# A change to a kernel

A Trainium2 kernel in Tile for eight cores. Each change is traced through the code before it is run; then its result is given, and at the end why.

## The inputs

From the reference program:

~~~python
D_MODEL = 1024
BATCH = 1
SEQ = 1024
DEPTH = 1
D_ATT = D_MODEL // 2
D_SSM = D_MODEL - D_ATT
HEAD_DIM = 64
ATT_HEADS = D_ATT // HEAD_DIM
ATT_KV_HEADS = 2
GQA = ATT_HEADS // ATT_KV_HEADS
KV_DIM = ATT_KV_HEADS * HEAD_DIM
L_CMP = 32
CMP_STRIDE = 16
L_SLC = 64
TOP_N = 8
WIN = 256
QBLK = 128
FORCE_SCORE = 1.0e4
NEG_INF = -1.0e30
SSM_HEAD_DIM = 64
SSM_HEADS = D_SSM // SSM_HEAD_DIM
SSM_GROUPS = 2
HEADS_PER_GROUP = SSM_HEADS // SSM_GROUPS
D_STATE = 128
CONV_W = 4
SSD_CHUNK = 128
D_CONV = D_SSM + 2 * SSM_GROUPS * D_STATE
N_EGROUPS = 4
EXPERTS_PER_GROUP = 4
N_EXPERTS = N_EGROUPS * EXPERTS_PER_GROUP
TOP_K_INNER = 2
D_EXPERT = 256
SPLIT_SIZES = (D_ATT, KV_DIM, KV_DIM, KV_DIM, KV_DIM, KV_DIM, KV_DIM, ATT_HEADS * 3, D_SSM, D_CONV, SSM_HEADS)
D_IN = sum(SPLIT_SIZES)
EPS = 1e-6
kernel_name = "nsa_ssd_hymba_hiermoe_trunk"
~~~

The reference program's inputs, by name, type and shape, before any split over the cores:

~~~text
x: bfloat16 [1, 1024, 1024]
attn_norm_w: bfloat16 [1, 1024]
w_in: bfloat16 [1, 1024, 2848]
q_norm_w: bfloat16 [1, 64]
k_norm_w: bfloat16 [1, 3, 64]
cmp_pe: bfloat16 [1, 2, 32, 64]
cmp_w1: bfloat16 [1, 2, 2048, 64]
cmp_w2: bfloat16 [1, 2, 64, 64]
attn_out_norm_w: bfloat16 [1, 512]
conv_w: bfloat16 [1, 4, 1024]
conv_b: bfloat16 [1, 1024]
dt_bias: bfloat16 [1, 8]
A_log: bfloat16 [1, 8]
D_skip: bfloat16 [1, 8]
ssm_norm_w: bfloat16 [1, 512]
w_out: bfloat16 [1, 1024, 1024]
ffn_norm_w: bfloat16 [1, 1024]
router_g_w: bfloat16 [1, 1024, 4]
router_g_b: bfloat16 [1, 4]
router_e_w: bfloat16 [1, 1024, 16]
router_e_b: bfloat16 [1, 16]
w_gate: bfloat16 [1, 16, 1024, 256]
w_up: bfloat16 [1, 16, 1024, 256]
w_down: bfloat16 [1, 16, 256, 1024]
~~~

## The kernel

This version passes the check below. Parts that the changes do not touch are left out, as marked.

~~~python
import numpy as np
from concourse import mybir
import concourse.bass as bass
F32 = mybir.dt.float32
BF = mybir.dt.bfloat16
H = mybir.dt.float16
AF = mybir.ActivationFunctionType
ALU = mybir.AluOpType
AX = mybir.AxisListType
GROUPS = [list(range(8))]
EPS = 1e-6
NEG = -60000.0
def input_shard_spec():
    ax = ("core_a", "core_b", "hbm")
    return {
        "w_gate": (None, ax, None, None),
        "w_up": (None, ax, None, None),
        "w_down": (None, ax, None, None),
    }
def _tables():
    slopes = np.exp2(-8.0 * (np.arange(8) + 1) / 8).astype(np.float32)
    p = np.arange(128)
# ... lines 23 to 62 left out
    st[:, 256:768] = np.tile(Mc.T, (1, 4))
    st[:, 768:896] = Wm
    st[:, 896:1408] = np.tile(Wm.T, (1, 4))
# ... lines 66 to 72 left out
def kernel(tc, ins, outs):
    nc = tc.nc
    V, S, G, T, SP = nc.vector, nc.scalar, nc.gpsimd, nc.tensor, nc.sync
# ... lines 76 to 80 left out
    with es:
        P0 = es.enter_context(tc.tile_pool(name="p0", bufs=1))
        pw = es.enter_context(tc.tile_pool(name="pw", bufs=2, space=bass.MemoryType.PSUM))
        pt = es.enter_context(tc.tile_pool(name="pt", bufs=1, space=bass.MemoryType.PSUM))
        pm = es.enter_context(tc.tile_pool(name="pm", bufs=1, space=bass.MemoryType.PSUM))
        px = es.enter_context(tc.tile_pool(name="px", bufs=2, space=bass.MemoryType.PSUM))
        po = es.enter_context(tc.tile_pool(name="po", bufs=2, space=bass.MemoryType.PSUM))
        es2 = es.enter_context(ExitStack())
        P1 = es2.enter_context(tc.tile_pool(name="p1", bufs=1))
        SC = es2.enter_context(tc.tile_pool(name="sc", bufs=2))
        es3 = ExitStack()
        PA = es3.enter_context(tc.tile_pool(name="pa", bufs=1, side="right"))
        cur = [P1]
        def sb(shape, dt, name, pool=None):
            return (pool or cur[0]).tile(shape, dt, name=name)
        def psw():
            return pw.tile([128, 512], F32, name="psw", tag="w")
        def pst():
            return pt.tile([128, 1024], H, name="pst", tag="t")
        def psm():
            return pm.tile([128, 512], F32, name="psm", tag="m")
        def psmt():
            return pm.tile([128, 1024], H, name="psmt", tag="m")
        def psx():
            return px.tile([128, 512], F32, name="psx", tag="x")
        def psxt():
            return px.tile([128, 1024], H, name="psxt", tag="x")
        def pso():
            return po.tile([128, 512], F32, name="pso", tag="o")
        def mm(out, l, r, start, stop, skip=False):
            return T.matmul(out, l, r, start=start, stop=stop, skip_group_check=skip)
# ... lines 112 to 114 left out
        xt = sb([128, 1024], BF, "xt", P0)
# ... lines 116 to 123 left out
        W = sb([128, 8, 2848], BF, "W", PA)
# ... lines 125 to 137 left out
        KAs = sb([128, 8, 2, 128], H, "KAs")
        KAw = sb([128, 3, 2, 128], H, "KAw")
        KAo = sb([128, 2, 128], H, "KAo")
        QA = [sb([128, 4, 128], H, f"QA{g}") for g in range(2)]
        QAw = [sb([128, 4, 128], H, f"QAw{g}") for g in range(2)]
        mnd = [sb([128, 8, 105], H, f"mnd{i}") for i in range(2)]
# ... lines 144 to 154 left out
        for lo, hi in ((1816, 2200), (2200, 2584), (2584, 2840)):
# ... lines 156 to 172 left out
        KW = sb([128, 10, 514], H, "KW")
        G.memset(KW[:, 0:2, :], 0.0)
        ident = st[:, 0:128]
# ... lines 176 to 183 left out
        rs_n = [0]
        def rstd(ssq, n, rows, cols):
            rs_n[0] += 1
            t = sb([rows, cols], F32, f"rs{rs_n[0]}")
            V.tensor_scalar(t[:], ssq, 1.0 / n, EPS, ALU.mult, ALU.add)
            r = sb([rows, cols], F32, f"rr{rs_n[0]}")
            G.tensor_tensor(r[:], t[:], mhalf[0:rows, 0:cols], ALU.pow)
            return r
        def acc(ka, tile_ap):
            return (
                lambda g: ka[:, g, :],
                lambda g: tile_ap[:, g * 128:(g + 1) * 128],
                lambda g: tile_ap[:, 256 + g * 65:321 + g * 65],
                lambda g: tile_ap[:, 386 + g * 64:450 + g * 64],
            )
        mallw = sb([128, 8], F32, "mallw")
        malls = sb([128, 8], F32, "malls")
        m3 = sb([128, 8, 3], F32, "m3")
        def wm(h):
            g, hh = h // 4, h % 4
            ps = psx()
            mm(ps[:, 0:256], QAw[g][:, hh, :], KAw[:, 0:2, g, :], True, False, True)
            mm(ps[:, 256:384], QAw[g][:, hh, :], KAw[:, 2, g, :], False, False, True)
            mm(ps[:, 0:128], ident, Wm, False, False, True)
            mm(ps[:, 256:384], ident, Mc, False, True, True)
            V.tensor_reduce(mallw[:, h:h + 1], ps[:, 0:384], AX.X, ALU.max)
        def sel_units(g):
            def own():
                ps = psx()
                for hh in range(4):
                    mm(ps[:, hh * 128:(hh + 1) * 128], QA[g][:, hh, :], KAo[:, g, :], hh == 0, False, True)
                    mm(ps[:, hh * 128:(hh + 1) * 128], ident, Mc, False, hh == 3, True)
                V.tensor_reduce(m3[:, 4 * g:4 * g + 4, 2], ps[:].rearrange("p (h t) -> p h t", h=4), AX.X, ALU.max)
            def unit(hh, hf):
                ps = psx()
                mm(ps[:], QA[g][:, hh, :], KAs[:, 4 * hf:4 * hf + 4, g, :], True, True)
                V.tensor_reduce(m3[:, 4 * g + hh, hf:hf + 1], ps[:], AX.X, ALU.max)
            return [own] + [lambda hh=hh, hf=hf: unit(hh, hf) for hh in range(4) for hf in range(2)]
        def sel_max_done(g):
            V.tensor_reduce(malls[:, 4 * g:4 * g + 4], m3[:, 4 * g:4 * g + 4, :], AX.X, ALU.max)
        def put_max(Qa, mall, md, g):
            V.tensor_scalar(md[:, 4 * g:4 * g + 4, 96], mall[:, 4 * g:4 * g + 4], -1.0, None, ALU.mult)
            mf = md[:].rearrange("p h s -> p (h s)")
            ps = pst()
            for hh in range(4):
                h = 4 * g + hh
                T.transpose(ps[0:104, hh * 128:(hh + 1) * 128], mf[:, h * 104:h * 104 + 104], ident)
            S.copy(Qa[g][96:104], ps[96:104, 0:512].rearrange("p (h t) -> p h t", h=4))
        def steps(Qa, slots, mask_k, g):
            O = []
            pTs = {}
            def score(si):
                ka, kb = slots[si][0:2]
                p2 = psw()
                mk = mask_k.get(si)
                mm(p2[:], ka(g), Qa[g][:], True, False)
                mm(p2[:], kb(g), QB[:, 4 * g:4 * g + 4, :], False, mk is None)
                if mk is not None:
                    mm(p2[:], ident, mk, False, True)
                pTs[si] = SC.tile([128, 4, 128], H, name="pT", tag="pT", bufs=4)
                S.activation(pTs[si][:].rearrange("p h t -> p (h t)"), p2[:], AF.Exp)
            def value(si):
                if si == 0:
                    O.append(pso())
                vv, vl = slots[si][2:4]
                for hh in range(4):
                    mm(O[0][:, hh * 65:hh * 65 + 65], pTs[si][:, hh, :], vv(g), si == 0 and hh == 0, False, True)
                    mm(O[0][:, hh * 65:hh * 65 + 64], pTs[si][:, hh, :], vl(g), False, si == len(slots) - 1 and hh == 3, True)
            n = len(slots)
            out = [lambda: score(0)]
            for si in range(n):
                if si + 1 < n:
                    out.append(lambda si=si: score(si + 1))
                out.append(lambda si=si: value(si))
            def norm(nm, gi, first=False):
                cf = sb([128, 4], F32, f"cf{nm}{g}")
                ov = O[0][:, 0:260].rearrange("p (h e) -> p h e", e=65)
                V.reciprocal(cf[:], ov[:, :, 64])
                V.tensor_tensor(cf[:], cf[:], gt[:, 4 * g:4 * g + 4, gi], ALU.mult)
                tmp = SC.tile([128, 4, 64], F32, name="otmp", tag="otmp")
                if first:
                    return V.tensor_tensor(oat[:, 4 * g:4 * g + 4, :], ov[:, :, 0:64], cf[:].unsqueeze(2).to_broadcast([128, 4, 64]), ALU.mult)
                V.tensor_tensor(tmp[:], ov[:, :, 0:64], cf[:].unsqueeze(2).to_broadcast([128, 4, 64]), ALU.mult)
                V.tensor_add(oat[:, 4 * g:4 * g + 4, :], oat[:, 4 * g:4 * g + 4, :], tmp[:])
            return out, norm
        def merge(a, b):
            i = j = 0
            while i < len(a) or j < len(b):
                if j >= len(b) or (i < len(a) and i * len(b) <= j * len(a)):
                    a[i]()
                    i += 1
                else:
                    b[j]()
                    j += 1
        with tc.manual_schedule(engines={mybir.EngineType.PE}):
            wrm = sb([128, 512], H, "wrm", PA)
            V.memset(wrm[:], 0.0)
            pwm = psm()
            for i in range(26):
                mm(pwm[:], wrm[:, 0:128], wrm[:], i == 0, False)
            uT = sb([128, 2, 8, 148], H, "uT", PA)
            def n1(xin, rows, nm):
                sq = SC.tile([128, 1024], BF, name="sq", tag="big")
                ss = sb([rows, 1], F32, "ss" + nm)
                S.activation(sq[0:rows, :], xin, AF.Square, accum_out=ss[:])
                u = SC.tile([128, 1024], F32, name="u32", tag="big2")
                V.tensor_tensor(u[0:rows, :], xin, nw[0:rows, :], ALU.mult)
                return u, rstd(ss[:], 1024, rows, 1)
            def n2h(u, r, rows):
                uh = SC.tile([128, 1024], H, name="uh", tag="uh")
                S.activation(uh[0:rows, :], u[0:rows, :], AF.Copy, scale=r[:, 0:1])
                return uh
            def n2l(u, r, rows, uh):
                ul = SC.tile([128, 1024], H, name="ul", tag="ul")
                V.scalar_tensor_tensor(ul[0:rows, :], u[0:rows, :], r[:, 0:1], uh[0:rows, :], ALU.mult, ALU.subtract)
                return ul
            def uT_own(i, t):
                ps = psxt()
                for k in range(8):
                    T.transpose(ps[:, k * 128:(k + 1) * 128], t[:, k * 128:(k + 1) * 128], ident)
                (V.tensor_copy if i == 0 else S.copy)(uT[:, i, :, 3:131], ps[:].rearrange("p (k t) -> p k t", k=8))
            def uT_halo(i, t):
                ps = psxt()
                for k in range(8):
                    T.transpose(ps[:, k * 20:k * 20 + 19], t[0:19, k * 128:(k + 1) * 128], ident[0:19, 0:19])
                pv = ps[:, 0:160].rearrange("p (k t) -> p k t", k=8)
                V.tensor_copy(uT[:, i, :, 0:3], pv[:, :, 0:3])
                V.tensor_copy(uT[:, i, :, 131:147], pv[:, :, 3:19])
            uo, ro = n1(xt[:], 128, "o")
            uhalo, rhalo = n1(xh[:], 19, "h")
            psk = psw()
            oh = n2h(uo, ro, 128)
            uT_own(0, oh)
# ... lines 317 to 329 left out
            sqk = SC.tile([128, 512], F32, name="sqk", tag="big")
# ... lines 331 to 333 left out
            kn = SC.tile([128, 4, 64], F32, name="kn", tag="kn")
            V.tensor_tensor(kn[:].rearrange("p (s g) d -> p s g d", s=2), kv4[:, :, 0:2, :], qkw[:, 128:256].rearrange("p (s d) -> p s d", s=2).unsqueeze(2).to_broadcast([128, 2, 2, 64]), ALU.mult)
            rk = rstd(ss[:, 8:12], 64, 128, 4)
            pp = px.tile([128, 1024], BF, name="ppe", tag="x")
# ... lines 338 to 350 left out
            def kcbuild(kv):
                for g in range(2):
                    for hf in range(2):
                        src = kc32[kv][:, g, 16 * hf:16 * hf + 128].rearrange("p (n l) -> p l n", l=16)
                        dh = kcb[kv][:, 16 * hf:16 * hf + 16, 8 * g:8 * g + 8]
                        (S.copy if kv else V.tensor_copy)(dh, src)
                        V.tensor_sub(kcb[kv][:, 16 * hf:16 * hf + 16, 16 + 8 * g:24 + 8 * g], src, dh)
# ... lines 358 to 360 left out
            def qmm(i):
                for k in range(8):
                    mm(psq[:], uT[:, i, k, 3:131], W[:, k, 0:512], k == 0 and i == 0, k == 7 and i == 1)
            qmm(0)
            knw = SC.tile([128, 4, 64], F32, name="knw", tag="kn")
# ... lines 366 to 403 left out
            KS = sb([128, 8, 514], H, "KS")
            def ag_k(dst, pay, stm):
                with tc.collective(replica_groups=GROUPS, shared_outs=[dst], sems=1, stream=stm) as cc:
                    inc = cc.remote_dma_broadcast_einops(dst, pay[:], remote_sem=cc.sems[0], repeat="R p f -> S p R f")
                    cc.wait_inc(cc.sems[0], inc, acquire=[dst])
            ag_k(KW[:, 2:10, :], payw, "kw")
            KL = sb([128, 2, 514], H, "KL")
# ... lines 411 to 429 left out
            sqq = SC.tile([128, 512], F32, name="sqq", tag="big")
# ... lines 431 to 435 left out
            qn = SC.tile([128, 8, 64], F32, name="qn", tag="qn")
# ... lines 437 to 444 left out
            def xbc(grp):
                ps = psw()
                first, last = True, grp[-1]
                for a, ii in enumerate(grp):
                    for k in range(8):
                        for i in range(2):
                            mm(ps[:, a * 131:(a + 1) * 131], W[:, k, 1816 + 128 * ii:1944 + 128 * ii], uT[:, i, k, 0:131], first, ii == last and k == 7 and i == 1, True)
                            first = False
                S.copy(xc[:, grp[0]:last + 1, :], ps[:, 0:131 * len(grp)].rearrange("p (a t) -> p a t", t=131))
            def conv_m(grp):
                V.tensor_scalar(xc[:, grp[0]:grp[-1] + 1, 0:3], xc[:, grp[0]:grp[-1] + 1, 0:3], tab[:, 56:57], None, ALU.mult)
                for ii in grp:
                    S.activation(xa[:, ii, :], xc[:, ii, 0:128], AF.Identity, bias=cw[:, 4, ii:ii + 1], scale=cw[:, 0, ii:ii + 1])
            def conv_v(grp):
                for j in range(1, 4):
                    for ii in grp:
                        V.scalar_tensor_tensor(xa[:, ii, :], xc[:, ii, j:j + 128], cw[:, j, ii:ii + 1], xa[:, ii, :], ALU.mult, ALU.add)
            def conv_g(lo):
                V.tensor_scalar(xc[:, lo:lo + 2, 0:3], xc[:, lo:lo + 2, 0:3], tab[:, 56:57], None, ALU.mult)
                ctmp = SC.tile([128, 2, 128], F32, name="ctmp", tag="ctmp", bufs=1)
                for j in range(4):
                    wj = cw[:, j, lo:lo + 2].unsqueeze(2).to_broadcast([128, 2, 128])
                    G.tensor_tensor((ctmp if j else xa[:, lo:lo + 2])[:], xc[:, lo:lo + 2, j:j + 128], wj, ALU.mult)
                    G.tensor_tensor(xa[:, lo:lo + 2], xa[:, lo:lo + 2], cw[:, 4, lo:lo + 2].unsqueeze(2).to_broadcast([128, 2, 128]) if j == 0 else ctmp[:], ALU.add)
# ... lines 469 to 484 left out
            kcg = sb([128, 8, 48], H, "kcg")
            with tc.collective(replica_groups=GROUPS, shared_outs=[kcg[:]], sems=1, stream="c1") as cc:
                inc = cc.remote_dma_broadcast_einops(kcg[:], pc[:], remote_sem=cc.sems[0], repeat="R p f -> S p R f")
                cc.wait_inc(cc.sems[0], inc, acquire=[kcg[:]])
            qnw = SC.tile([128, 8, 64], F32, name="qnw", tag="qn")
            V.tensor_tensor(qnw[:], qn[:], rq[:].unsqueeze(2).to_broadcast([128, 8, 64]), ALU.mult)
            qsrc = sb([128, 8, 2, 64], H, "qsrc")
            S.copy(qsrc[:, :, 1, :], qnw[:])
            V.tensor_sub(qsrc[:, :, 0, :], qnw[:], qsrc[:, :, 1, :])
            pp = pm.tile([128, 1024], BF, name="pcw", tag="m")
# ... lines 495 to 503 left out
            G.tensor_copy(KAw[0:64, 0:2], KL[0:64, :, 0:256].rearrange("p s (g t) -> p s g t", g=2))
            for dst in (W[0:1, 0, 1304:1306], KAs[64:65, 0, 0, 0:2], onw[0:1, 0:2], onw[0:1, 512:514], fw[0:1, 0:2], sv[0:1, 24:26], sv[0:1, 28:30], wr[0:1, 0, 0:2], wr[0:1, 0, 4:6]):
                (V if dst.tensor is W[:].tensor else G).tensor_copy(dst, KL[0:1, 0, 0:2])
            SP.dma_start(out=W[:, :, 1304:1816], in_=w_in[:, :, 1304:1816])
            SP.dma_start(out=KAs[64:128], in_=augs_d[:, :, :, :])
            SP.dma_start(out=onw[:, 0:512], in_=ins["attn_out_norm_w"][0].partition_broadcast(128))
            SP.dma_start(out=onw[:, 512:1024], in_=ins["ssm_norm_w"][0].partition_broadcast(128))
            SP.dma_start(out=fw[:], in_=ins["ffn_norm_w"][0].partition_broadcast(128))
            SP.dma_start(out=sv[:, 24:28], in_=ins["router_g_b"][0].partition_broadcast(128))
            SP.dma_start(out=sv[:, 28:44], in_=ins["router_e_b"][0].partition_broadcast(128))
            SP.dma_start(out=wr[:, :, 0:4], in_=ins["router_g_w"][0].rearrange("(k p) n -> p k n", p=128))
            SP.dma_start(out=wr[:, :, 4:20], in_=ins["router_e_w"][0].rearrange("(k p) n -> p k n", p=128))
            ag_k(KS[:], pays, "ks")
            xbc((3, 4, 5))
            QB = sb([128, 8, 128], H, "QB")
            ps = pst()
            for h in range(8):
                T.transpose(ps[:, h * 128:(h + 1) * 128], qsrc[:, h].rearrange("p a d -> p (a d)"), ident)
            pv = ps[:].rearrange("p (h t) -> p h t", h=8)
            S.copy(QB[:], pv)
            for hf in range(2):
                G.tensor_copy(KAs[0:64, 4 * hf:4 * hf + 4], KS[0:64, 4 * hf:4 * hf + 4, 0:256].rearrange("p s (g t) -> p s g t", g=2))
            for g in range(2):
                V.tensor_copy(QAw[g][0:64], QB[64:128, 4 * g:4 * g + 4])
            conv_m((0, 1, 2))
            conv_m((3,))
            conv_g(4)
            kcv = kcg[:].rearrange("p r (a n) -> p r a n", a=6)
            psS = psx()
            for h in range(8):
                g = h // 4
                mm(psS[:, h * 64:(h + 1) * 64], QB[:, h, :], kcv[:, :, g, :], h == 0, False, True)
                mm(psS[:, h * 64:(h + 1) * 64], QB[:, h, :], kcv[:, :, 2 + g, :], False, False, True)
            mm(psS[:], ident, tabh[:], False, True, True)
            wslots = [acc(KAw[:, 0], KL[:, 0, :]), acc(KAw[:, 1], KL[:, 1, :]), acc(KAw[:, 2], payw[:])]
            sslots = [acc(KAs[:, r], KS[:, r, :]) for r in range(8)] + [acc(KAo, pays)]
            w0, wn0 = steps(QAw, wslots, {0: WmT, 2: McT}, 0)
            w1_, wn1 = steps(QAw, wslots, {0: WmT, 2: McT}, 1)
            sc3 = psS[:].rearrange("p (h n) -> p h n", h=8)
            mc = sb([128, 8], F32, "mc")
            V.tensor_reduce(mc[:], sc3, AX.X, ALU.max)
            V.tensor_scalar(mc[:], mc[:], -30000.0, None, ALU.max)
            sc2 = SC.tile([128, 8, 64], F32, name="sc2", tag="sc")
            V.tensor_tensor(sc2[:], sc3, mc[:].unsqueeze(2).to_broadcast([128, 8, 64]), ALU.subtract)
            ec = SC.tile([128, 8, 64], F32, name="ec", tag="ec")
            S.activation(ec[:], sc2[:], AF.Exp)
            xbc((6, 7))
            for g in range(2):
                S.copy(QA[g][0:64], QB[64:128, 4 * g:4 * g + 4])
            conv_g(6)
            a = sb([128, 8], F32, "a")
            V.scalar_tensor_tensor(a[:], dt[:], -1.0, An[:], ALU.mult, ALU.mult)
            psa = psm()
            mm(psa[:, 0:8], tri, a[:], True, False, True)
            mm(psa[:, 8:16], ones[:], a[:], False, True, True)
# ... lines 559 to 574 left out
            pcm = SC.tile([128, 8, 64], F32, name="pcm", tag="ec")
# ... lines 576 to 578 left out
            def zmm(k):
                for i in range(2):
                    mm(psz[:], uT[:, i, k, 3:131], W[:, k, 1304:1816], k == 0 and i == 0, k == 7 and i == 1)
            def z_fin():
                S.activation(zs[:], psz[:], AF.Tanh, scale=0.5)
                V.scalar_tensor_tensor(zs[:], zs[:], 1.0, psz[:], ALU.add, ALU.mult)
            for k in range(4):
                zmm(k)
# ... lines 587 to 589 left out
            pch = sb([128, 8, 64], H, "pch")
            S.copy(pch[:], pcm[:])
            imp = sb([128, 2, 64], F32, "imp")
            V.tensor_reduce(imp[:], pcm[:].rearrange("p (g h) n -> p g n h", g=2), AX.X, ALU.add)
            i4 = imp[:].rearrange("p g (j a) -> p g j a", a=4)
            sco = sb([128, 2, 16], F32, "sco")
            V.tensor_reduce(sco[:], i4, AX.X, ALU.add)
            V.scalar_tensor_tensor(sco[:], i4[:, :, :, 3], -0.5, sco[:], ALU.mult, ALU.add)
            V.scalar_tensor_tensor(sco[:, :, 1:16], i4[:, :, 0:15, 3], 0.5, sco[:, :, 1:16], ALU.mult, ALU.add)
            V.tensor_tensor(sco[:], sco[:], tab[:, 0:16].unsqueeze(1).to_broadcast([128, 2, 16]), ALU.mult)
            V.tensor_tensor(sco[:], sco[:], tab[:, 16:32].unsqueeze(1).to_broadcast([128, 2, 16]), ALU.add)
            mx8 = sb([128, 2, 8], F32, "mx8")
            bsrc = sb([128, 2, 80], H, "bsrc")
            V.memset(bsrc[:], 0.0)
            slm = sb([128, 2, 16], F32, "slm")
            for g in range(2):
                V.max(mx8[:, g, :], sco[:, g, :])
                V.scalar_tensor_tensor(slm[:, g, :], sco[:, g, :], mx8[:, g, 7:8], tab[:, 32:48], ALU.is_ge, ALU.mult)
            V.tensor_scalar(bsrc[:, :, 64:80], slm[:], -NEG, NEG, ALU.mult, ALU.add)
            psb = pst()
            for g in range(2):
                T.transpose(psb[0:80, g * 128:(g + 1) * 128], bsrc[:, g, :], ident)
            for g in range(2):
                V.tensor_copy(QA[g][64:80], psb[64:80, g * 128:(g + 1) * 128].unsqueeze(1).to_broadcast([16, 4, 128]))
            wm(2)
            wm(3)
            xb = sb([128, 8, 128], H, "xb")
            xbl = sb([128, 4, 128], H, "xbl")
            xth = SC.tile([128, 1024], F32, name="xth", tag="big2")
            xaf = xa[:].rearrange("p i t -> p (i t)")
            def x1():
                S.activation(xth[:], xaf, AF.Tanh)
            def x2():
                xl = SC.tile([128, 1024], F32, name="xl", tag="big2")
                V.scalar_tensor_tensor(xl[:], xth[:], 1.0, xaf, ALU.add, ALU.mult)
                S.copy(xb[:].rearrange("p i t -> p (i t)"), xl[:])
                G.tensor_sub(xbl[:].rearrange("p i t -> p (i t)"), xl[:, 0:512], xb[:, 0:4].rearrange("p i t -> p (i t)"))
            oat = sb([128, 8, 64], F32, "oat")
            vcs = sb([128, 2, 8, 8], H, "vcs")
            vcm = sb([64, 2, 128], H, "vcm")
            pcT = sb([64, 8, 128], H, "pcT")
            def vc_t():
                ps = pst()
                for i in range(2):
                    V.tensor_copy(vcs[:, i], kcv[:, :, 4 + i, :])
                    T.transpose(ps[0:64, i * 128:(i + 1) * 128], vcs[:, i].rearrange("p r n -> p (r n)"), ident)
                V.tensor_copy(vcm[:], ps[0:64, 0:256].rearrange("p (i d) -> p i d", i=2))
            def pc_t():
                ps = pst()
                for h in range(8):
                    T.transpose(ps[0:64, h * 128:(h + 1) * 128], pch[:, h, :], ident)
                S.copy(pcT[:], ps[0:64].rearrange("p (h t) -> p h t", h=8))
            u0, u1 = sel_units(0), sel_units(1)
            es3.close()
            PL = es.enter_context(tc.tile_pool(name="pl", bufs=1, side="right", reuse_waits="tile"))
            wo = sb([128, 8, 1024], BF, "wo", PL)
            SP.dma_start(out=wo[:], in_=ins["w_out"][0].rearrange("(k p) n -> p k n", p=128))
            Lm = sb([128, 8, 128], H, "Lm", PL)
            GT = sb([128, 2, 128], F32, "GT", PL)
            psy_ = []
            def d_cb():
                pcb = psm()
                for g in range(2):
                    mm(pcb[:, g * 128:(g + 1) * 128], xb[:, 4 + g, :], xb[:, 6 + g, :], g == 0, g == 1, True)
                S.copy(GT[:].rearrange("p g t -> p (g t)"), pcb[:, 0:256])
            def d_seg(g):
                ps = psm()
                for hh in range(4):
                    h = 4 * g + hh
                    mm(ps[:, hh * 128:(hh + 1) * 128], a[:, h:h + 1].to_broadcast([128, 128]), tri, hh == 0, False, True)
                mm(ps[:], ident, McT, False, True, True)
                sg = SC.tile([128, 4, 128], F32, name="sg", tag="uh")
                for hh in range(4):
                    S.activation(sg[:, hh, :], ps[:, hh * 128:(hh + 1) * 128], AF.Exp, bias=nacs[:, 4 * g + hh:4 * g + hh + 1])
                V.tensor_tensor(Lm[:, 4 * g:4 * g + 4, :], sg[:], GT[:, g, :].unsqueeze(1).to_broadcast([128, 4, 128]), ALU.mult)
            def d_y():
                psy = psm()
                psy_.append(psy)
                for h in range(8):
                    mm(psy[:, h * 64:(h + 1) * 64], Lm[:, h, :], Xh[:, h, :], h == 0, h == 7, True)
            xsB = sb([128, 2, 128], H, "xsB")
            xs32 = sb([128, 8, 64], F32, "xs32")
            xs = xs32[:]
            Xf = sb([128, 8, 64], F32, "Xf", PL)
            Xh = sb([128, 8, 64], H, "Xh", PL)
            Xd = sb([128, 8, 64], H, "Xd", PL)
            stp = sb([128, 8, 33], mybir.dt.int32, "stp", PL)
            stg = sb([128, 8, 33], mybir.dt.int32, "stg", PL)
            ys = sb([128, 8, 64], F32, "ys", PL)
            sing = sb([128, 8, 64], H, "sing", PL)
            def xs_hi():
                ps = psmt()
                for ii in range(6):
                    T.transpose(ps[:, ii * 128:(ii + 1) * 128], xb[:, ii, :], ident)
                V.tensor_copy(xsB[:], ps[:, 512:768].rearrange("p (i t) -> p i t", i=2))
                S.copy(xs32[:].rearrange("p h d -> p (h d)"), ps[:, 0:512])
            def xs_lo():
                ps = psmt()
                for ii in range(4):
                    T.transpose(ps[:, ii * 128:(ii + 1) * 128], xbl[:, ii, :], ident)
                V.tensor_tensor(xs32[:].rearrange("p h d -> p (h d)"), xs32[:].rearrange("p h d -> p (h d)"), ps[:, 0:512], ALU.add)
            def x_dt():
                G.tensor_tensor(Xf[:], xs, dt[:].unsqueeze(2).to_broadcast([128, 8, 64]), ALU.mult)
                S.copy(Xh[:], Xf[:])
                G.tensor_tensor(Xd[:], Xf[:], dec[:].unsqueeze(2).to_broadcast([128, 8, 64]), ALU.mult)
                G.tensor_tensor(ys[:], xs, sv[:, 16:24].unsqueeze(2).to_broadcast([128, 8, 64]), ALU.mult)
            def ocmp():
                psO = pso()
                for h in range(8):
                    g = h // 4
                    for i in range(2):
                        mm(psO[:, h * 64:(h + 1) * 64], pcT[:, h, :], vcm[:, i, g * 64:(g + 1) * 64], h == 0 and i == 0, h == 7 and i == 1, True)
                tmp = SC.tile([128, 8, 64], F32, name="ocm", tag="qn")
                V.tensor_tensor(tmp[:], psO[:].rearrange("p (h d) -> p h d", h=8), gt[:, :, 0:1].to_broadcast([128, 8, 64]), ALU.mult)
                V.tensor_add(oat[:], oat[:], tmp[:])
            def states():
                pss = psm()
                for g in range(2):
                    mm(pss[:, g * 256:(g + 1) * 256], xsB[:, g, :], Xd[:, 4 * g:4 * g + 4, :], g == 0, g == 1, True)
                S.copy(stp[:, :, 0:32].bitcast(H), pss[:].rearrange("p (h d) -> p h d", h=8))
                V.tensor_copy(stp[:, :, 32:33].bitcast(F32), acs[:, 8:16].unsqueeze(2))
                with tc.collective(replica_groups=GROUPS, shared_outs=[stg[:]], sems=1, stream="c3") as cc:
                    inc = cc.remote_dma_broadcast_einops(stg[:], stp[:], remote_sem=cc.sems[0], rearrange="R p S f -> S p R f")
                    cc.wait_inc(cc.sems[0], inc, acquire=[stg[:]])
            def scan():
                eat = sb([128, 8], F32, "eat")
                S.activation(eat[:].unsqueeze(2), stg[:, :, 32:33].bitcast(F32), AF.Exp)
                sin = sb([128, 8, 64], F32, "sin", PL)
                V.memset(sin[:, 0, :], 0.0)
                for r in range(7):
                    V.scalar_tensor_tensor(sin[:, r + 1, :], sin[:, r, :], eat[:, r:r + 1], stg[:, r, 0:32].bitcast(H), ALU.mult, ALU.add)
                sinh = sb([128, 8, 64], H, "sinh", PL)
                V.tensor_copy(sinh[:], sin[:])
                with tc.collective(replica_groups=GROUPS, shared_outs=[sing[:]], sems=1, stream="c4") as cc:
                    inc = cc.remote_dma_broadcast_einops(sing[:], sinh[:], remote_sem=cc.sems[0], rearrange="R p S f -> S p R f")
                    cc.wait_inc(cc.sems[0], inc, acquire=[sing[:]])
            def y_off():
                psf = psm()
                for g in range(2):
                    mm(psf[:, g * 256:(g + 1) * 256], xb[:, 6 + g, :], sing[:, 4 * g:4 * g + 4, :], g == 0, g == 1, True)
                V.tensor_tensor(yo[:], psf[:].rearrange("p (h d) -> p h d", h=8), ein[:].unsqueeze(2).to_broadcast([128, 8, 64]), ALU.mult)
                V.tensor_add(yo[:], yo[:], ys[:])
                V.scalar_tensor_tensor(yz[:], yo[:].rearrange("p h d -> p (h d)"), 0.5, zs[:], ALU.mult, ALU.mult)
            def y_add():
                V.tensor_tensor(ys[:], ys[:], psy_[0][:].rearrange("p (h d) -> p h d", h=8), ALU.add)
            yo = sb([128, 8, 64], F32, "yo", PL)
            yz = sb([128, 512], F32, "yz", PL)
            mix = sb([128, 2, 1024], H, "mix", PL)
            mT = sb([128, 2, 8, 128], H, "mT", PL)
            sq_a = sb([128, 512], BF, "sq_a", PL)
            m32_a = sb([128, 512], F32, "m32_a", PL)
            so_a = sb([128, 2], F32, "so_a", PL)
            def norm_y():
                so = sb([128, 2], F32, "so_y")
                sq = SC.tile([128, 512], F32, name="sqo", tag="big")
                for g in range(2):
                    S.activation(sq[:, g * 256:(g + 1) * 256], yz[:, g * 256:(g + 1) * 256], AF.Square, accum_out=so[:, g:g + 1])
                m32 = SC.tile([128, 512], F32, name="m32", tag="ul")
                V.tensor_tensor(m32[:], yz[:], onw[:, 512:1024], ALU.mult)
                r = rstd(so[:], 256, 128, 2)
                for g in range(2):
                    sl = slice(g * 256, (g + 1) * 256)
                    ml = slice(512 + g * 256, 768 + g * 256)
                    S.activation(mix[:, 0, ml], m32[:, sl], AF.Copy, scale=r[:, g:g + 1])
                    V.scalar_tensor_tensor(mix[:, 1, ml], m32[:, sl], r[:, g:g + 1], mix[:, 0, ml], ALU.mult, ALU.subtract)
            def mixT(hf, i):
                ps = pst()
                for k in range(4):
                    kk = hf * 4 + k
                    T.transpose(ps[:, k * 128:(k + 1) * 128], mix[:, i, kk * 128:(kk + 1) * 128], ident)
                V.tensor_copy(mT[:, i, hf * 4:hf * 4 + 4, :], ps[:, 0:512].rearrange("p (k t) -> p k t", k=4))
            def half_a(g):
                sl = slice(g * 256, (g + 1) * 256)
                src = oat[:, 4 * g:4 * g + 4, :].rearrange("p h d -> p (h d)")
                S.activation(sq_a[:, sl], src, AF.Square, accum_out=so_a[:, g:g + 1])
                V.tensor_tensor(m32_a[:, sl], src, onw[:, sl], ALU.mult)
            wg = sb([128, 2, 8, 256], BF, "wg", PL)
            wu = sb([128, 2, 8, 256], BF, "wu", PL)
            wd = sb([128, 2, 2, 1024], BF, "wd", PL)
            def w_load(e, after):
                for w in (wg[0:1, e, 0, 0:2], wu[0:1, e, 0, 0:2], wd[0:1, e, 0, 0:2]):
                    G.tensor_copy(w, after)
                SP.dma_start(out=wg[:, e], in_=ins["w_gate"][0, e].rearrange("(k p) f -> p k f", p=128))
                SP.dma_start(out=wu[:, e], in_=ins["w_up"][0, e].rearrange("(k p) f -> p k f", p=128))
                SP.dma_start(out=wd[:, e], in_=ins["w_down"][0, e].rearrange("(k p) f -> p k f", p=128))
            x1()
            u0[0]()
            put_max(QAw, mallw, mnd[0], 0)
            vc_t()
            x2()
            u0[1]()
            pc_t()
            wm(4)
            z_fin()
            u0[2]()
            wm(5)
            u0[3]()
            xs_hi()
            w0[0]()
            wm(6)
            w0[1]()
            u0[4]()
            wm(7)
            w0[2]()
            xs_lo()
            u0[5]()
            w0[3]()
            x_dt()
            u0[6]()
            w0[4]()
            u0[7]()
            w0[5]()
            u0[8]()
            sel_max_done(0)
            put_max(QA, malls, mnd[1], 0)
            s0, sn0 = steps(QA, sslots, {8: McT}, 0)
            s1, sn1 = steps(QA, sslots, {8: McT}, 1)
            wn0("w", 2, True)
            fill = u1[0:2] + [d_cb, states, lambda: w_load(0, stg[0:1, 0, 0:1].bitcast(H))] + u1[2:6] + [lambda: put_max(QAw, mallw, mnd[0], 1)] + u1[6:] + [lambda: d_seg(0)]
            merge(s0[0:10], fill)
            sel_max_done(1)
            put_max(QA, malls, mnd[1], 1)
            scan()
            merge(s0[10:], w1_ + [lambda: d_seg(1)])
            wn1("w", 2, True)
            sn0("s", 1)
            w_load(1, sing[0:1, 0, 0:2])
            merge(s1[0:12], [ocmp, d_y, y_add, y_off])
            norm_y()
            half_a(0)
            for f in s1[12:]:
                f()
            mixT(1, 0)
            mixT(1, 1)
            po_ = [psx(), psx()]
            def oproj(ks, iis, first, last):
                for nh in range(2):
                    for i in iis:
                        for k in ks:
                            mm(po_[nh][:], mT[:, i, k, :], wo[:, k, nh * 512:(nh + 1) * 512], first and i == iis[0] and k == ks[0], last and i == iis[-1] and k == ks[-1])
            sn1("s", 1)
            oproj((4, 5, 6, 7), (0, 1), True, False)
            half_a(1)
            V.tensor_add(so_a[:, 0:1], so_a[:, 0:1], so_a[:, 1:2])
            r = rstd(so_a[:, 0:1], 512, 128, 1)
            S.activation(mix[:, 0, 0:512], m32_a[:], AF.Copy, scale=r[:, 0:1])
            mixT(0, 0)
            V.scalar_tensor_tensor(mix[:, 1, 0:512], m32_a[:], r[:, 0:1], mix[:, 0, 0:512], ALU.mult, ALU.subtract)
            oproj((0, 1, 2, 3), (0,), False, False)
            mixT(0, 1)
            hres = sb([128, 1024], F32, "hres", P0)
            for nh in range(2):
                for k in range(4):
                    mm(po_[nh][:], mT[:, 1, k, :], wo[:, k, nh * 512:(nh + 1) * 512], False, k == 3)
                V.tensor_tensor(hres[:, nh * 512:(nh + 1) * 512], po_[nh][:], xt[:, nh * 512:(nh + 1) * 512], ALU.add)
        es2.close()
        PB = es.enter_context(tc.tile_pool(name="pb", bufs=1, reuse_waits="tile"))
        SB = es.enter_context(tc.tile_pool(name="sb2", bufs=2, reuse_waits="tile"))
        cur[0] = PB
        s2 = sb([128, 3], F32, "s2")
        hw = sb([128, 1024], F32, "hw")
        for nh in range(2):
            cs = slice(nh * 512, nh * 512 + 512)
            sq = sb([128, 512], BF, f"sq2{nh}")
            S.activation(sq[:], hres[:, cs], AF.Square, accum_out=s2[:, nh:nh + 1])
            V.tensor_tensor(hw[:, cs], hres[:, cs], fw[:, cs], ALU.mult)
        V.tensor_add(s2[:, 2:3], s2[:, 0:1], s2[:, 1:2])
        r2 = rstd(s2[:, 2:3], 1024, 128, 1)
        u2h = sb([128, 1024], H, "u2h")
        u2l = sb([128, 1024], H, "u2l")
        u2T = [sb([128, 8, 128], H, f"u2T{i}") for i in range(2)]
        ps = pst()
        for nh in range(2):
            cs = slice(nh * 512, nh * 512 + 512)
            S.activation(u2h[:, cs], hw[:, cs], AF.Copy, scale=r2[:, 0:1])
            for k in range(4 * nh, 4 * nh + 4):
                T.transpose(ps[:, k * 128:(k + 1) * 128], u2h[:, k * 128:(k + 1) * 128], ident)
        pv = ps[:].rearrange("p (k t) -> p k t", k=8)
        V.tensor_copy(u2T[0][:, 0:4], pv[:, 0:4])
        S.copy(u2T[0][:, 4:8], pv[:, 4:8])
        for nh in range(2):
            cs = slice(nh * 512, nh * 512 + 512)
            V.scalar_tensor_tensor(u2l[:, cs], hw[:, cs], r2[:, 0:1], u2h[:, cs], ALU.mult, ALU.subtract)
        ps = psmt()
        for k in range(8):
            T.transpose(ps[:, k * 128:(k + 1) * 128], u2l[:, k * 128:(k + 1) * 128], ident)
        V.tensor_copy(u2T[1][:], ps[:].rearrange("p (k t) -> p k t", k=8))
        ps = psw()
        for i in range(2):
            for k in range(8):
                mm(ps[:, 0:20], u2T[i][:, k, :], wr[:, k, :], i == 0 and k == 0, i == 1 and k == 7)
        lg = sb([128, 20], F32, "lg")
        V.tensor_tensor(lg[:], ps[:, 0:20], sv[:, 24:44], ALU.add)
# ... lines 883 to 893 left out
        def dispatch(sl, nm):
            pay = PB.tile([128, 2, 8, 4, 64], H, name="pay" + nm, tag="pay")
            xg = sb([128, 2, 8, 4, 64], H, "xg" + nm)
            for hf in range(2):
# ... lines 898 to 908 left out
                with tc.collective(replica_groups=GROUPS, shared_outs=[xg[:, hf]], sems=1, stream=f"x{nm}{hf}") as cc:
                    inc = cc.remote_dma_broadcast_einops(xg[:, hf].rearrange("p r k s -> p r (k s)"), pay[:, hf].rearrange("p r k s -> p r (k s)"), remote_sem=cc.sems[0], rearrange="R p S f -> S p R f")
                    cc.wait_inc(cc.sems[0], inc, acquire=[xg[:, hf]])
            return xg
        xgA = dispatch(slice(0, 64), "a")
# ... lines 914 to 938 left out
        def weights(sl, nm):
            pay = PB.tile([128, 8, 130], H, name="payc" + nm, tag="payc")
            cg = PB.tile([128, 8, 130], H, name="cg" + nm, tag="cg")
# ... lines 942 to 953 left out
        PT = sb([64, 2, 4, 128], H, "PT")
        def unperm(i):
            ps = pst()
            for g in range(4):
                T.transpose(ps[0:64, g * 128:(g + 1) * 128], oh[:, g, 64 * i:64 * i + 64], ident)
            V.tensor_copy(PT[:, i], ps[0:64, 0:512].rearrange("p (g t) -> p g t", g=4))
        hTA = sb([128, 2, 2, 8, 64], BF, "hTA")
        hTB = sb([128, 2, 2, 8, 64], BF, "hTB")
        NQ = 4
        CW = 1024 // NQ
        def gate_up(hT, xg, cg):
            for e in range(2):
                for f in range(2):
# ... lines 967 to 972 left out
                    sg_ = SB.tile([128, 512], BF, name="sgl", tag="sgl")
                    S.activation(sg_[:], pg[:], AF.Silu)
                    sc_ = SB.tile([128, 512], BF, name="sgc", tag="sgc")
                    V.tensor_mul(sc_[:].rearrange("p (r t) -> p r t", r=8), sg_[:].rearrange("p (r t) -> p r t", r=8), cg[:, :, e * 64:(e + 1) * 64])
                    V.tensor_mul(hT[:, e, f], sc_[:].rearrange("p (r t) -> p r t", r=8), pu[:].rearrange("p (r t) -> p r t", r=8))
        def down(hT, cs, w, dst):
            for b in range(4):
                ps = psx() if b % 2 else psw()
                for j in range(4):
                    mm(ps[:, 0:w], hT[:, j // 2, j % 2, 2 * b:2 * b + 2, :], wd[:, j // 2, j % 2, cs], j == 0, j == 3)
                V.tensor_copy(dst[:, 2 * b, :], ps[0:64, 0:w])
                S.copy(dst[:, 2 * b + 1, :], ps[64:128, 0:w])
# ... lines 985 to 990 left out
        E_ = mybir.EngineType
        more = nc.values_load(flag[0:1, 0:1], engines=[E_.PE, E_.DVE, E_.Activation, E_.Pool])
        with tc.If(more > 0):
# ... lines 994 to 997 left out
            for q in range(2):
                cs = slice(q * 512, (q + 1) * 512)
                ypB = PB.tile([64, 8, 512], BF, name=f"ypB{q}", tag="ypB")
                down(hTB, cs, 512, ypB[:])
                yrB = PB.tile([64, 8, 512], BF, name=f"yrB{q}", tag="yrB")
# ... lines 1003 to 1010 left out
        def send(q):
            cs = slice(q * CW, (q + 1) * CW)
            yp = PB.tile([64, 8, CW], BF, name=f"yp{q}", tag="yp", bufs=4)
            down(hTA, cs, CW, yp[:])
            yrs[q] = PB.tile([64, 8, CW], BF, name=f"yr{q}", tag="yr", bufs=4)
            with tc.collective(replica_groups=GROUPS, shared_outs=[yrs[q][:]], sems=1, stream=f"y{q}") as cc:
                inc = cc.remote_dma_broadcast_einops(yrs[q][:], yp[:], remote_sem=cc.sems[0], rearrange="R p S n -> S p R n")
                cc.wait_inc(cc.sems[0], inc, acquire=[yrs[q][:]])
        def finish(q):
            cs = slice(q * CW, (q + 1) * CW)
            ps = pso()
            for r in range(8):
                mm(ps[:, 0:CW], PT[:, 0, r // 2, :], yrs[q][:, r, :], r == 0, r == 7)
            oq = sb([128, CW], BF, f"oq{q}", PB)
            V.tensor_tensor(oq[:], hres[:, cs], ps[:, 0:CW], ALU.add)
            og = PB.tile([128, 8, CW], BF, name=f"og{q}", tag="og", bufs=3)
            with tc.collective(replica_groups=GROUPS, shared_outs=[og[:]], sems=1, stream=f"o{q}") as cc:
                inc = cc.remote_dma_broadcast_einops(og[:], oq[:], remote_sem=cc.sems[0], repeat="R p n -> S p R n")
                cc.wait_inc(cc.sems[0], inc, acquire=[og[:]])
            SP.dma_start(out=outs[0][0].rearrange("(r p) n -> p r n", p=128)[:, :, cs], in_=og[:])
        with tc.manual_schedule(engines={E_.PE, E_.DVE, E_.Activation}):
# ... lines 1032 to 1038 left out
~~~

## The check

Each version is built for the chip and then run in the instruction-level simulator with its race detector on. The run must end, and the outputs must be finite and agree with the reference within bounds. A version can fail by a data race, a semaphore race, a deadlock, NaN or inf, wrong values, a read of memory that it has not written, or a refusal by the build. The simulator fills memory that was never written with NaN and refuses most reads of bytes that still belong to an earlier tile. Tile gives a tile its slot at its first write; tiles of one tag take their slots in the order in which the code first writes them, while other ready work may be reordered; a deadlock over slots is found when the kernel is built.

## Change 1, to the kernel above

~~~diff
--- before.py
+++ after.py
@@ -275,7 +275,7 @@
                 else:
                     b[j]()
                     j += 1
-        with tc.manual_schedule(engines={mybir.EngineType.PE}):
+        with tc.manual_schedule(engines={mybir.EngineType.PE, mybir.EngineType.Pool}):
             wrm = sb([128, 512], H, "wrm", PA)
             V.memset(wrm[:], 0.0)
             pwm = psm()
@@ -521,13 +521,13 @@
                 T.transpose(ps[:, h * 128:(h + 1) * 128], qsrc[:, h].rearrange("p a d -> p (a d)"), ident)
             pv = ps[:].rearrange("p (h t) -> p h t", h=8)
             S.copy(QB[:], pv)
-            for hf in range(2):
-                G.tensor_copy(KAs[0:64, 4 * hf:4 * hf + 4], KS[0:64, 4 * hf:4 * hf + 4, 0:256].rearrange("p s (g t) -> p s g t", g=2))
-            for g in range(2):
-                V.tensor_copy(QAw[g][0:64], QB[64:128, 4 * g:4 * g + 4])
             conv_m((0, 1, 2))
             conv_m((3,))
             conv_g(4)
+            for hf in range(2):
+                (V if hf else G).tensor_copy(KAs[0:64, 4 * hf:4 * hf + 4], KS[0:64, 4 * hf:4 * hf + 4, 0:256].rearrange("p s (g t) -> p s g t", g=2))
+            for g in range(2):
+                V.tensor_copy(QAw[g][0:64], QB[64:128, 4 * g:4 * g + 4])
             kcv = kcg[:].rearrange("p r (a n) -> p r a n", a=6)
             psS = psx()
             for h in range(8):
@@ -617,13 +617,17 @@
             xbl = sb([128, 4, 128], H, "xbl")
             xth = SC.tile([128, 1024], F32, name="xth", tag="big2")
             xaf = xa[:].rearrange("p i t -> p (i t)")
-            def x1():
-                S.activation(xth[:], xaf, AF.Tanh)
-            def x2():
-                xl = SC.tile([128, 1024], F32, name="xl", tag="big2")
-                V.scalar_tensor_tensor(xl[:], xth[:], 1.0, xaf, ALU.add, ALU.mult)
-                S.copy(xb[:].rearrange("p i t -> p (i t)"), xl[:])
+            xl = SC.tile([128, 1024], F32, name="xl", tag="big2")
+            def x1(lo, hi):
+                sl = slice(lo * 128, hi * 128)
+                S.activation(xth[:, sl], xaf[:, sl], AF.Tanh)
+            def xm():
+                V.scalar_tensor_tensor(xl[:, 0:512], xth[:, 0:512], 1.0, xaf[:, 0:512], ALU.add, ALU.mult)
+                S.copy(xb[:, 0:4].rearrange("p i t -> p (i t)"), xl[:, 0:512])
                 G.tensor_sub(xbl[:].rearrange("p i t -> p (i t)"), xl[:, 0:512], xb[:, 0:4].rearrange("p i t -> p (i t)"))
+            def xbc_fin(lo):
+                sl = slice(lo * 128, lo * 128 + 256)
+                V.scalar_tensor_tensor(xb[:, lo:lo + 2].rearrange("p i t -> p (i t)"), xth[:, sl], 1.0, xaf[:, sl], ALU.add, ALU.mult)
             oat = sb([128, 8, 64], F32, "oat")
             vcs = sb([128, 2, 8, 8], H, "vcs")
             vcm = sb([64, 2, 128], H, "vcm")
@@ -677,17 +681,17 @@
             stg = sb([128, 8, 33], mybir.dt.int32, "stg", PL)
             ys = sb([128, 8, 64], F32, "ys", PL)
             sing = sb([128, 8, 64], H, "sing", PL)
-            def xs_hi():
-                ps = psmt()
-                for ii in range(6):
-                    T.transpose(ps[:, ii * 128:(ii + 1) * 128], xb[:, ii, :], ident)
-                V.tensor_copy(xsB[:], ps[:, 512:768].rearrange("p (i t) -> p i t", i=2))
-                S.copy(xs32[:].rearrange("p h d -> p (h d)"), ps[:, 0:512])
-            def xs_lo():
-                ps = psmt()
-                for ii in range(4):
-                    T.transpose(ps[:, ii * 128:(ii + 1) * 128], xbl[:, ii, :], ident)
-                V.tensor_tensor(xs32[:].rearrange("p h d -> p (h d)"), xs32[:].rearrange("p h d -> p (h d)"), ps[:, 0:512], ALU.add)
+            def xs_mm():
+                ps = psm()
+                for i, src in enumerate((xb, xbl)):
+                    for ii in range(4):
+                        mm(ps[:, ii * 128:(ii + 1) * 128], src[:, ii, :], ident, i == 0 and ii == 0, i == 1 and ii == 3, True)
+                S.copy(xs32[:].rearrange("p h d -> p (h d)"), ps[:])
+            def xB_t():
+                ps = pst()
+                for ii in range(2):
+                    T.transpose(ps[:, ii * 128:(ii + 1) * 128], xb[:, 4 + ii, :], ident)
+                V.tensor_copy(xsB[:], ps[:, 0:256].rearrange("p (i t) -> p i t", i=2))
             def x_dt():
                 G.tensor_tensor(Xf[:], xs, dt[:].unsqueeze(2).to_broadcast([128, 8, 64]), ALU.mult)
                 S.copy(Xh[:], Xf[:])
@@ -772,76 +776,109 @@
                 SP.dma_start(out=wg[:, e], in_=ins["w_gate"][0, e].rearrange("(k p) f -> p k f", p=128))
                 SP.dma_start(out=wu[:, e], in_=ins["w_up"][0, e].rearrange("(k p) f -> p k f", p=128))
                 SP.dma_start(out=wd[:, e], in_=ins["w_down"][0, e].rearrange("(k p) f -> p k f", p=128))
-            x1()
+            x1(0, 4)
+            xm()
             u0[0]()
             put_max(QAw, mallw, mnd[0], 0)
             vc_t()
-            x2()
             u0[1]()
             pc_t()
             wm(4)
+            w0[0]()
             z_fin()
             u0[2]()
+            xs_mm()
             wm(5)
+            w0[1]()
             u0[3]()
-            xs_hi()
-            w0[0]()
+            x_dt()
+            x1(4, 6)
+            xbc_fin(4)
             wm(6)
-            w0[1]()
+            w0[2]()
             u0[4]()
             wm(7)
-            w0[2]()
-            xs_lo()
+            w0[3]()
             u0[5]()
-            w0[3]()
-            x_dt()
+            x1(6, 8)
+            xbc_fin(6)
+            xB_t()
+            w0[4]()
             u0[6]()
-            w0[4]()
+            w0[5]()
             u0[7]()
-            w0[5]()
             u0[8]()
             sel_max_done(0)
             put_max(QA, malls, mnd[1], 0)
             s0, sn0 = steps(QA, sslots, {8: McT}, 0)
             s1, sn1 = steps(QA, sslots, {8: McT}, 1)
             wn0("w", 2, True)
-            fill = u1[0:2] + [d_cb, states, lambda: w_load(0, stg[0:1, 0, 0:1].bitcast(H))] + u1[2:6] + [lambda: put_max(QAw, mallw, mnd[0], 1)] + u1[6:] + [lambda: d_seg(0)]
+            fill = u1[0:2] + [d_cb, states, lambda: w_load(0, stg[0:1, 0, 0:1].bitcast(H))] + u1[2:5] + [lambda: d_seg(0)] + u1[5:7] + [lambda: put_max(QAw, mallw, mnd[0], 1)] + u1[7:] + [lambda: d_seg(1)]
             merge(s0[0:10], fill)
             sel_max_done(1)
             put_max(QA, malls, mnd[1], 1)
             scan()
-            merge(s0[10:], w1_ + [lambda: d_seg(1)])
+            merge(s0[10:], w1_ + [d_y])
+            y_add()
             wn1("w", 2, True)
             sn0("s", 1)
             w_load(1, sing[0:1, 0, 0:2])
-            merge(s1[0:12], [ocmp, d_y, y_add, y_off])
+            def mixT(ks, i):
+                ps = pst()
+                for k in ks:
+                    T.transpose(ps[:, k * 128:(k + 1) * 128], mix[:, i, k * 128:(k + 1) * 128], ident)
+                sl = slice(ks[0], ks[-1] + 1)
+                V.tensor_copy(mT[:, i, sl, :], ps[:, ks[0] * 128:(ks[-1] + 1) * 128].rearrange("p (k t) -> p k t", t=128))
+            po_ = []
+            def op(nh, i, ks, first=False, last=False):
+                for k in ks:
+                    mm(po_[nh][:], mT[:, i, k, :], wo[:, k, nh * 512:(nh + 1) * 512], first and k == ks[0], last and k == ks[-1])
+            def mix_a(g):
+                half_a(g)
+                sl = slice(g * 256, (g + 1) * 256)
+                V.tensor_copy(mix[:, 0, sl], m32_a[:, sl])
+                V.tensor_sub(mix[:, 1, sl], m32_a[:, sl], mix[:, 0, sl])
+            A0, A1, Y = (0, 1), (2, 3), (4, 5, 6, 7)
+            hresY = sb([128, 1024], F32, "hresY", PL)
+            def y_out():
+                for nh in range(2):
+                    po_.append(psx())
+                    for i in range(2):
+                        op(nh, i, Y, i == 0, i == 1)
+                    V.tensor_tensor(hresY[:, nh * 512:nh * 512 + 512], po_[nh][:], xt[:, nh * 512:nh * 512 + 512], ALU.add)
+            for f in s1[0:6]:
+                f()
+            y_off()
+            ocmp()
+            for f in s1[6:10]:
+                f()
             norm_y()
-            half_a(0)
-            for f in s1[12:]:
+            for f in s1[10:16]:
                 f()
-            mixT(1, 0)
-            mixT(1, 1)
-            po_ = [psx(), psx()]
-            def oproj(ks, iis, first, last):
+            mixT(Y, 0)
+            mixT(Y, 1)
+            s1[16]()
+            s1[17]()
+            mix_a(0)
+            mixT(A0, 0)
+            mixT(A0, 1)
+            y_out()
+            po_ = [psw(), psw()]
+            sn1("s", 1)
+            mix_a(1)
+            for i in range(2):
                 for nh in range(2):
-                    for i in iis:
-                        for k in ks:
-                            mm(po_[nh][:], mT[:, i, k, :], wo[:, k, nh * 512:(nh + 1) * 512], first and i == iis[0] and k == ks[0], last and i == iis[-1] and k == ks[-1])
-            sn1("s", 1)
-            oproj((4, 5, 6, 7), (0, 1), True, False)
-            half_a(1)
+                    op(nh, i, A0, i == 0)
             V.tensor_add(so_a[:, 0:1], so_a[:, 0:1], so_a[:, 1:2])
-            r = rstd(so_a[:, 0:1], 512, 128, 1)
-            S.activation(mix[:, 0, 0:512], m32_a[:], AF.Copy, scale=r[:, 0:1])
-            mixT(0, 0)
-            V.scalar_tensor_tensor(mix[:, 1, 0:512], m32_a[:], r[:, 0:1], mix[:, 0, 0:512], ALU.mult, ALU.subtract)
-            oproj((0, 1, 2, 3), (0,), False, False)
-            mixT(0, 1)
+            ra = rstd(so_a[:, 0:1], 512, 128, 1)
+            mixT(A1, 0)
+            mixT(A1, 1)
             hres = sb([128, 1024], F32, "hres", P0)
             for nh in range(2):
-                for k in range(4):
-                    mm(po_[nh][:], mT[:, 1, k, :], wo[:, k, nh * 512:(nh + 1) * 512], False, k == 3)
-                V.tensor_tensor(hres[:, nh * 512:(nh + 1) * 512], po_[nh][:], xt[:, nh * 512:(nh + 1) * 512], ALU.add)
+                cs = slice(nh * 512, nh * 512 + 512)
+                for i in range(2):
+                    op(nh, i, A1, False, i == 1)
+                V.scalar_tensor_tensor(hres[:, cs], po_[nh][:], ra[:, 0:1], hresY[:, cs], ALU.mult, ALU.add)
         es2.close()
         PB = es.enter_context(tc.tile_pool(name="pb", bufs=1, reuse_waits="tile"))
         SB = es.enter_context(tc.tile_pool(name="sb2", bufs=2, reuse_waits="tile"))
~~~

### Trace

1. The diff in order.
 a. `manual_schedule` gains `Pool`, so GpSimd work in that block follows written order.
 b. The two `KAs[0:64]` copies and the two `QAw` copies move below `conv_g(4)`; the `hf=1` copy goes to VectorE.
 c. `x1/x2` become `x1(lo, hi)`, `xm`, `xbc_fin`; tiles `xth`, `xl` (tag "big2", 2 slots), `xb`, `xbl`.
 d. `xs_hi/xs_lo` become `xs_mm` (tag "m", matmuls by `ident` into an fp32 tile) and `xB_t` (tag "t").
 e. The calls are reordered: `w0[...]`, `z_fin`, `x_dt`, `d_seg`, `put_max`, `d_y`, `y_add`.
 f. `mixT`, `op`, `mix_a` and `y_out` replace the old projection; `hresY` is new in `PL`; `po_` is bound twice; `hres` is formed by a VectorE scalar_tensor_tensor.

2. Pool order. Can a Pool instruction now stand ahead of one it depends on? The Pool sequence at (b) is: copies of `KL[0:1, 0, 0:2]`, the send of `pays` to `KS` in `ag_k`, `conv_g(4)`, the copy of `KS` for hf=0, `conv_g(6)`, the `tensor_sub` in `xm`, then `x_dt`. Each reads things written earlier in the text. The later `w_load(0, stg...)` waits for c3, whose send in `states` is written just before it in `fill`; `w_load(1, sing...)` follows `scan`, which sends c4. All eight cores run one text, so every core sends before its Pool reaches the copy that needs the arrival. No cycle comes from the text. Ordering between Pool instructions still comes from Tile's dependencies; the Trainium skill's GPSIMD page says consecutive Pool instructions are not a barrier between cores, and `conv_g`'s operands keep the same partitions anyway.

3. Moved copies. `KAs` rows 64:128 come from `SP.dma_start(out=KAs[64:128]...)`, rows 0:64 from the copies. The first printed readers are the `sel_units` matmuls, well below. `QAw[g][0:64]` is read by `wm`; the first printed call is `wm(2)`, also below. Lines 559-574 and 587-589 are left out and may hold `wm(0)` and `wm(1)`, but both ranges lie after the new position. The VectorE copy starts at partition 0 on both sides and is SBUF to SBUF: legal.

4. `xth` and `xl`. `x1(0, 4)` writes `xth[:, 0:512]`, then `xm` first-writes `xl[:, 0:512]`. With two slots of "big2", `xth` takes one and `xl` the other; `xth` lives until `xbc_fin(6)`. Does a later "big2" tile need a slot in between? None is printed after `xl`. `xl[:, 512:1024]` is never written; is it read? `xm` reads only `0:512` and `xbc_fin` reads `xth` and `xaf`. Never read.

5. `xb`. `xm` writes indices 0..3, `xbc_fin(4)` 4,5 and `xbc_fin(6)` 6,7. The view `xb[:, lo:lo + 2]` rearranged is 256 wide, as is `sl`: lo=4 gives 512:768, lo=6 gives 768:1024. Readers: the `tensor_sub` in `xm` 0..3 after its `S.copy`; `xs_mm` 0..3 after `xm`; `xB_t` 4,5 after `xbc_fin(4)`; `d_cb` 4..7 inside `fill`; `y_off` 6,7. All follow. The value is (tanh+1)*xa rounded to fp16, as before.

6. `xs_mm`. With `src[:, ii, :]` as stationary and `ident` moving, the product is the transpose. First trip i=0, ii=0 has start true and clears the bank; ii=1..3 find clear bits at disjoint 128-column pieces and overwrite; i=1, ii=0..3 accumulate `xbl`; ii=3 carries stop. 4*128 = 512 fp32 is exactly one bank. The PSUM page states this behaviour: a matmul without `first_mm` overwrites where the bit is clear and adds where it is set. The result is hi+lo, the sum formerly taken by VectorE.

7. Slots in PSUM, written order.
 Tag "m", one slot: `xs_mm`, `d_cb`, `states`, `d_seg(0)`, `d_seg(1)`, `d_y`, then `y_off`. `psy` stays held until `y_add()`, which is written directly after the merge and before `y_off()`. The slot is free by then.
 Tag "w", two slots: `w0[0]()` now precedes `z_fin()`. Could `psz` be one of them? Its allocation is unseen. If it is tag "w", it holds one slot while `w0[0]` uses the other, and `z_fin()` comes before `w0[1]()`. If it is tag "m", `z_fin()` comes before `xs_mm()`. If it is tag "o", `w0[2]` is the first `pso` taker, also later. Any of the three fits.
 Tag "o": w0, s0, w1, s1, then `ocmp`. `ocmp` needs the slot of w1 or s0 that s1 does not take; they are released by `wn1` and `sn0`, both written before.
 Tag "x": `y_out` uses one tile per nh and evacuates each.

8. Step lists. `w0` with n=3 has 6 entries; indices 0..5 are each called once, in order. `s1` with n=9 has 1+8+9 = 18 entries; the slices 0:6, 6:10, 10:16 and indices 16, 17 cover them. `u1` has 9; 0:2, 2:5, 5:7, 7: cover them. `pT` has four buffers; scores run at most one ahead of values in each list. While s0 and w1 interleave, at most two live tiles per list are needed.

9. Does `d_seg(1)` or `d_y` read something too early? `GT` comes from `d_cb` in the same `fill`, before both `d_seg`s. `Lm` is complete after `fill`; `Xh` is written by `x_dt`. `x_dt` now comes after `xs_mm` and `wm(5)`; it reads `xs32`, written whole by `S.copy(..., ps[:])`, and `dt`, `dec`, `sv`, which are older. `Xd` and `xsB` precede `states`. `ys` is written by `x_dt`, then `y_add`, then read by `y_off`. `put_max(QAw, mallw, mnd[0], 1)` moves within `fill` but stays before `w1_`.

10. Attention half. Is `oat[:, 0:4]` final at `mix_a(0)`? Its writers are `wn0` (first), `sn0` and `ocmp`; all are written earlier. Heads 4..7 get `wn1`, `ocmp`, then `sn1("s", 1)` just before `mix_a(1)`. `mix_a` stores unscaled hi and lo; `ra` scales the product. rstd is a per-row factor, so (m·wo)·ra equals (m·ra)·wo. `so_a` columns 0 and 1 are both written before the add. fp16 range is ample for gated value averages, judging by the printed scaling; the Trainium skill does not say anything against it.

11. Projection. `mixT(Y, 0)`: k=4..7 into ps columns 512:1024, copied to `mT[:, 0, 4:8]`. `mixT(A0, i)`: 0:256; `mixT(A1, i)`: 256:512. `y_out`: start at i=0, k=4; stop at i=1, k=7; then `hresY = po_ + xt`. After that `po_ = [psw(), psw()]`; closures read the new binding. A0 starts per nh at i=0, k=0; A1 stops at i=1, k=3. Each nh has its own tile, hence its own bank, so the start of nh=1 clears nothing of nh=0. s1's `psw` tiles were all read by their Exp. The final operation has one PSUM tensor input, `po_[nh]`, with `ra` and `hresY` in SBUF, so it keeps to the one-PSUM-input rule.

12. Lifetime. `ra` is from P1 and last read before `es2.close()`; `hresY` is in `PL`. `hres` is written in both halves before the next readers, the `AF.Square` activation and the multiply into `hw`.

13. Space. `hresY` adds 1024*4 = 4096 bytes per partition in `PL`, which stays open to the end alongside `PB` and `SB`. `PL` sums to about 75 KiB with it, and the printed `PB` tiles to some 114 KiB, with `SB` 4 KiB; `P0` and several `PB` tiles are in omitted lines, so the total cannot be formed. That leaves an open risk, not a finding.

14. Weighing. No ordering, slot, range or legality fault is found. The riskiest new accesses are the projection accumulations around the rebinding of `po_`, closed by `op(nh, i, A0, i == 0)` on two separate tiles, and the single "m" slot, closed by `y_add()` ahead of `y_off()`. What remains is the 4 KiB of growth and Pool's fixed order beside unseen lines. The forecast is a pass.

Verdict before the run: it passes the check (chance of passing: 80 in 100).

### Result

The version was refused by the build.

~~~text
ValueError: Not enough space for pool "sb2" with 4 kb per partition, max_allocated=0 in MemoryType.SB. There was 2.0625 kb per partition left
Pool allocated at kernel.py:972
~~~

## Trying a fix

The message says that pool "sb2" needs 4 kb per partition and that 2.0625 kb is left. Its tags "sgl" and "sgc" each take two slots of 512 bf16 values: 2 * 2 * 1024 = 4096 bytes, so the shortage is 1.9375 kb. Step 13 left exactly this as an open risk. The change adds `hresY = sb([128, 1024], F32, "hresY", PL)`, which is 1024 * 4 = 4096 bytes. `PL` is still open when `PB` and `SB` are placed, unlike `P1` and `SC`, which `es2.close()` frees. A repair has to give back at least 1.9375 kb there. `hres` in `P0` has the same shape, type and columns, and nothing touches it before the final operation. It can hold the partial sum first and be updated in place, which removes `hresY` and keeps the split projection.

~~~diff
--- before.py
+++ after.py
@@ -840,5 +840,5 @@
                 V.tensor_sub(mix[:, 1, sl], m32_a[:, sl], mix[:, 0, sl])
             A0, A1, Y = (0, 1), (2, 3), (4, 5, 6, 7)
-            hresY = sb([128, 1024], F32, "hresY", PL)
+            hres = sb([128, 1024], F32, "hres", P0)
             def y_out():
                 for nh in range(2):
@@ -846,5 +846,5 @@
                     for i in range(2):
                         op(nh, i, Y, i == 0, i == 1)
-                    V.tensor_tensor(hresY[:, nh * 512:nh * 512 + 512], po_[nh][:], xt[:, nh * 512:nh * 512 + 512], ALU.add)
+                    V.tensor_tensor(hres[:, nh * 512:nh * 512 + 512], po_[nh][:], xt[:, nh * 512:nh * 512 + 512], ALU.add)
             for f in s1[0:6]:
                 f()
@@ -874,10 +874,9 @@
             mixT(A1, 0)
             mixT(A1, 1)
-            hres = sb([128, 1024], F32, "hres", P0)
             for nh in range(2):
                 cs = slice(nh * 512, nh * 512 + 512)
                 for i in range(2):
                     op(nh, i, A1, False, i == 1)
-                V.scalar_tensor_tensor(hres[:, cs], po_[nh][:], ra[:, 0:1], hresY[:, cs], ALU.mult, ALU.add)
+                V.scalar_tensor_tensor(hres[:, cs], po_[nh][:], ra[:, 0:1], hres[:, cs], ALU.mult, ALU.add)
         es2.close()
         PB = es.enter_context(tc.tile_pool(name="pb", bufs=1, reuse_waits="tile"))
~~~

`PL` loses 4 kb and `P0` keeps its total, so 6.0625 kb should stand before "sb2", which takes 4. The in-place operation reads and writes `hres` at identical fp32 addresses and has one PSUM input, so each element is read before it is replaced. The later readers of `hres` wait for it. The remaining risk is a second fault that the space refusal hid, such as a slot cycle or Pool's fixed order beside left-out lines; the printed orders show none. Chance of passing: 83 in 100.

The patched version passed the check.

The run confirms that returning 4096 bytes to the pools that stay open lets "sb2" fit; the patched version was not run on a chip. The patch cures the fault. The split projection stays, and the partial sum now lies in `hres`. What it gives up is small: `hres` is live from `y_out` on. The remaining 2.0625 kb follows from the message by arithmetic and was not printed by the run. No other printed place needs mending.

## Why change 1 failed

The rule comes from the message: a pool must fit into what the pools still open leave. `PL` is entered on `es`, so `es2.close()` does not free it before `PB` and `SB`. Before the change the partial sums stayed in PSUM until `hres` was formed, so they needed no fp32 row of 1024 in `PL`.

On a chip. The build refuses this version, so no program exists and nothing reaches a chip.

The trace in hindsight. Step 13 visited the right place, noting that `PL` "stays open to the end alongside `PB` and `SB`", and then left the total as "an open risk". Step 14 turned that into a forecast of a pass at 80.

That assumed at least 4 KiB of slack. Step 13's own sums give roughly 75 + 114 + 4 = 193 KiB before `P0` and the omitted tiles, against about 208 KiB usable by the Trainium skill's SBUF page. Step 13 is false in saying that the printed `PB` tiles come to some 114 KiB: those come to about 106 KiB, and a second 8 KiB `xg` tile, from a `dispatch` call that is not printed, would give 114. `P0` visibly holds `xt` (2 KiB) and `hres` (4 KiB), which makes about 199 KiB with more still to add.

The exact margin depends on tiles that are not printed. Still, a new whole-row fp32 tile in a pool that lasts to the end was the largest risk and should have ranked first. The trace could also have asked whether the tile was needed: the patched version keeps the partial sum in `hres`, which already had its place in `P0`.

To carry over. When a change adds a tile to a pool that stays open past a phase change, add its bytes to the pools opened afterwards as well as to its own phase. If the printed part of that sum already comes near the usable size of a partition, rank a refusal for space first among the risks and lower the chance of passing to match.
